# A change to a kernel

A Trainium2 kernel in raw Bass. Each change is traced through the code before it is run; then its result is given, and at the end why.

## The inputs

From the reference program:

~~~python
D_MODEL = 1024
BATCH = 1
SEQ = 256
DEPTH = 2
DEC_BATCH = 8
DEC_SEQ = 1
PAST_LEN = 2048
PAGE_SIZE = 128
D_MIX = D_MODEL
W_A = D_MIX // 4
G_A = 4
CONV_A = 31
W_B = D_MIX // 2
H_B = 4
DH_B = W_B // H_B
CONV_B = 4
MLSTM_CHUNK = 64
W_C = D_MIX // 4
H_C = 4
DH_C = W_C // H_C
CONV_C = 4
RG_C = 8.0
D_IN = 2 * W_A + 2 * W_B + 2 * W_C
SPLITS = [W_A, 2 * W_A, 2 * W_A + W_B, 2 * W_A + 2 * W_B, 2 * W_A + 2 * W_B + W_C]
D_FF = 11 * D_MODEL // 4
N_EXPERTS = 8
TOP_K = 2
D_FF_EXPERT = D_FF // 2
N_DENSE = (DEPTH + 1) // 2
N_MOE = DEPTH // 2
NORM_EPS = 1e-6
LN_EPS = 1e-5
kernel_name = 'hymba_conformer_mlstm_rglru_moe_step'
~~~

The reference program's inputs, by name, type and shape:

~~~text
x_prompt: float32 [1, 256, 1024]
x_sample: float32 [8, 1, 1024]
state_conv_a: float32 [2, 8, 30, 256]
state_conv_b: float32 [2, 8, 3, 512]
state_mlstm_C: float32 [2, 8, 4, 128, 128]
state_mlstm_n: float32 [2, 8, 4, 128]
state_mlstm_m: float32 [2, 8, 4]
state_conv_c: float32 [2, 8, 3, 256]
state_rglru_h: float32 [2, 8, 256]
norm_mix_g: float32 [2, 1024]
w_in: float32 [2, 1024, 2048]
conv_a_w: float32 [2, 31, 256]
conv_a_b: float32 [2, 256]
ln_a_g: float32 [2, 256]
ln_a_b: float32 [2, 256]
conv_b_w: float32 [2, 4, 512]
conv_b_b: float32 [2, 512]
w_q: float32 [2, 4, 128, 128]
w_k: float32 [2, 4, 128, 128]
w_v: float32 [2, 4, 128, 128]
w_ig: float32 [2, 1536, 4]
b_ig: float32 [2, 4]
w_fg: float32 [2, 1536, 4]
b_fg: float32 [2, 4]
gn_b_g: float32 [2, 512]
skip_b: float32 [2, 512]
conv_c_w: float32 [2, 4, 256]
conv_c_b: float32 [2, 256]
w_ra: float32 [2, 4, 64, 64]
b_ra: float32 [2, 256]
w_ix: float32 [2, 4, 64, 64]
b_ix: float32 [2, 256]
lam: float32 [2, 256]
w_out: float32 [2, 1024, 1024]
norm_ffn_g: float32 [2, 1024]
w_gate: float32 [1, 1024, 2816]
w_up: float32 [1, 1024, 2816]
w_down: float32 [1, 2816, 1024]
w_router: float32 [1, 1024, 8]
b_router: float32 [1, 8]
we_gate: float32 [1, 8, 1024, 1408]
we_up: float32 [1, 8, 1024, 1408]
we_down: float32 [1, 8, 1408, 1024]
norm_final_g: float32 [1024]
~~~

## The kernel

This version passes the check below. Parts that the changes do not touch are left out, as marked.

~~~python
from contextlib import ExitStack
import numpy as np
import concourse.bass as bass
from concourse import mybir
F32, F32R, BF16 = mybir.dt.float32, mybir.dt.float32r, mybir.dt.bfloat16
I32, U32 = mybir.dt.int32, mybir.dt.uint32
ALU, ACT, AX = mybir.AluOpType, mybir.ActivationFunctionType, mybir.AxisListType
P = 128
D = 1024
KT = D // P
TP, NB = 256, 8
T = TP + NB
TILES = [(0, P), (P, P), (TP, NB)]
DEPTH = 2
CA, CB, CC = 31, 4, 4
H = 4
# ... lines 17 to 19 left out
EPS, LN_EPS = 1e-6, 1e-5
UNIT = 2048
NRAW, NHI = 6, 3
PB = 512
# ... lines 24 to 46 left out
UNITS = [(n, l, c0, w, ks) for n, l, c0, w, units in GROUPS for ks in units]
# ... lines 48 to 50 left out
FIRST_UNIT = [sum(len(g[4]) for g in GROUPS[:i]) for i in range(len(GROUPS) + 1)]
# ... lines 52 to 54 left out
def freed(g, half=None):
    half = half_of(g) if half is None else half
    return sum(half_of(i) == half for i in range(g + 1))
# ... lines 58 to 62 left out
EU = expert_units()
# ... lines 64 to 68 left out
COLS0 = 272
# ... lines 70 to 75 stand in the diff
    with ctx:
        def sem(name):
            return ctx.enter_context(nc.semaphore(name))
        def sb(name, shape, dt=F32, where=ctx):
            return where.enter_context(nc.sbuf_tensor(name, shape, dt))
# ... lines 81 to 85 left out
        nhi = sb("nhi", [P, KT, T], F32R)
        nlo = sb("nlo", [P, KT, T], F32R)
        ident = sb("ident", [P, P])
        ones = sb("ones", [P, P])
        gmean = sb("gmean", [P, P])
# ... lines 91 to 106 left out
        before = sb("before", [P, P], BF16)
        ones16 = sb("ones16", [P, P], BF16)
# ... lines 109 to 115 stand in the diff
        apad = sb("apad", [P, 2, 30 + T], where=mix)
        ac = sb("ac", [P, 2, T], where=mix)
        sga = sb("sga", [P, 2, T], where=mix)
        xbp = sb("xbp", [P, H, 3 + T], where=mix)
        cb = sb("cb", [P, H, T], where=mix)
        xcp = sb("xcp", [P, 2, 3 + T], where=mix)
        xcv = sb("xcv", [P, 2, T], where=mix)
        gg = sb("gg", [P, 2, T], where=mix)
        ra = sb("ra", [P, 2, T], where=mix)
        ix = sb("ix", [P, 2, T], where=mix)
# ... lines 126 to 140 stand in the diff
        gcol = sb("gcol", [P, H, 2], where=mix)
        gs = sb("gs", [NB, H], where=mix)
        st6 = sb("st6", [P, 3, H, 6], where=mix)
# ... lines 144 to 196 left out
        ps = ctx.enter_context(nc.psum_tensor("ps", [P, 8, PB], F32))
        raw_in = [sem(f"raw_in{i}") for i in range(NRAW)]
        hi_done, lo_done = sem("hi_done"), sem("lo_done")
        used = sem("unit_used")
        free = [sem("half0_free"), sem("half1_free")]
        S = {n: sem(n) for n in (
            "x0_in", "x1_in", "gain_in", "prm_in", "const_done", "lam_exp", "lam_abs", "lam_done",
            "pool_step", "act_step", "dve_step",
            "norm_sq", "norm_ps", "norm_rt", "norm_hi", "norm_lo",
# ... lines 206 to 216 stand in the diff
            "row_out", "col_ps", "col_done", "zero_done", "filled", "xn_done", "xtok_done", "off_done", "sel_done", "tT_hi", "tT_lo", "scattered", "gates_done", "fin_gain",
# ... lines 218 to 229 left out
        def B_(l, r, i, n=1):
            c = l * RB + r
            return prmB[:, i, c:c + n]
# ... lines 233 to 236 left out
        def bank(b, w=PB, p=P):
            return ps[0:p, b, 0:w]
        def token_rows(j, half, m):
# ... lines 240 to 248 stand in the diff
        wt = E[:, :, :].rearrange("p a b -> p (a b)").rearrange("p (j h i) -> p j h i", j=3, h=H)
        block = ctx.enter_context(nc.Block())
        @block.sync
        def _(sp):
# ... lines 253 to 256 left out
            def mixer_weights(l):
                if l > 0:
                    sp.wait_ge(free[0], freed(18))
                    sp.wait_ge(free[1], freed(19))
# ... lines 261 to 303 left out
        def _(pe):
# ... lines 305 to 309 left out
            def route_logits(half):
                if half == 0:
                    pe.wait_ge(S["router_w"], 1)
                pe.wait_ge(free[half], freed(24 + half))
# ... lines 314 to 317 left out
            def route_turns(half):
                pe.wait_ge(free[half], freed(24 + half))
                for j, (t0, m) in enumerate(TILES):
                    for k in range(4):
                        last = pe.transpose(ps[0:m, (4 if half else 1) + j, k * P:(k + 1) * P], xT[:, 4 * half + k, t0:t0 + m], ident[:, :])
                last.then_inc(S["tT_ps"], 1)
# ... lines 324 to 330 stand in the diff
                if before_it is not None:
                    pe.wait_ge(S["norm_rt"], before_it + 1)
                half = half_of(G)
                if freed(G) > 1:
                    pe.wait_ge(free[half], freed(G) - 1)
                for j in range(len(ks)) if units is None else units:
                    u = FIRST_UNIT[G] + j
                    if n is not None:
                        pe.wait_ge(S["norm_hi"], 2 * n + j + 1)
# ... lines 340 to 346 stand in the diff
                            first, end = (j, k) == (0, 0), (j, k) == (len(ks) - 1, len(ks[j]) - 1)
# ... lines 348 to 354 stand in the diff
                        norm(n)
            def conv(b, i, weights, src, state):
                o = bank(b + i, T)
# ... lines 358 to 362 left out
            def gate_weights(l):
                pe.wait_ge(S["mix_w"], 16 * MIX_DMAS * (l + 1))
                pe.wait_ge(S["wk_scaled"], l + 1)
                pe.wait_ge(free[1], freed(20 * l + 1))
# ... lines 367 to 429 left out
            def sample_queries(l, heads_):
# ... lines 431 to 435 left out
                else:
                    pe.wait_ge(S["nq_out"], 2 * l + 1)
# ... lines 438 to 443 left out
            def mixer_scores(l):
                pe.wait_ge(S["E_done"], l + 1)
                pe.wait_ge(S["dec_done"], l + 1)
# ... lines 447 to 463 stand in the diff
                    o = slice((h % 2) * (P + 1), (h % 2 + 1) * (P + 1))
                    pe.matmul(ps[:, 4 + h // 2, o], E[:, h, 0:P], v1[:, 0, h, :], start=True, stop=True)
# ... lines 466 to 469 left out
                last.then_inc(S["num_ps"], 1)
            def mixer_turn_back(l):
                pe.wait_ge(S["h_norm"], l + 1)
                ht = E[:, :, :].rearrange("p a b -> p (a b)").rearrange("p (t c) -> p t c", t=3)
                for h in range(H):
                    for j, (t0, n) in enumerate(TILES):
# ... lines 476 to 498 stand in the diff
                mixer_broadcast(l)
                mixer_keys_turned(l)
# ... lines 501 to 518 stand in the diff
                    group(20 * l + g, nhi, nlo)
                group(20 * l + 2, nhi, nlo, (0,))
                gate_weights(l)
# ... lines 522 to 534 stand in the diff
                if l == 0:
                    for g in range(12):
                        group(6 + g, nhi, nlo)
# ... lines 538 to 564 left out
            def expert(it):
# ... lines 566 to 568 left out
                def into_hidden(c, b):
                    _, g, k0, kt, w = EU[c]
                    ready(c)
                    hi, lo = unit(whi, c, kt, w), unit(low, c, kt, w)
# ... lines 573 to 577 left out
                def down(c):
                    _, g, k0, kt, w = EU[c]
                    ready(c)
                    hi, lo = unit(whi, c, kt, w), unit(low, c, kt, w)
# ... lines 582 to 595 left out
                first = isinstance(it, int) and it == 0
# ... lines 597 to 652 left out
        def _(act):
            steps = [0]
            def step(ins):
                steps[0] += 1
                ins.then_inc(S["act_step"], 1)
            def settle():
                act.wait_ge(S["act_step"], steps[0])
# ... lines 660 to 662 left out
            def hi(u):
                n = UNITS[u][3] * len(UNITS[u][4])
                act.wait_ge(raw_in[u % NRAW], landed(u))
                if u >= NHI:
                    act.wait_ge(used, u - NHI + 1)
                act.activation(whi[:, u % NHI, 0:n], raw[:, u % NRAW, 0:n], ACT.Copy).then_inc(hi_done, 1)
# ... lines 669 to 687 left out
            def layer(l):
                U = FIRST_UNIT[20 * l]
# ... lines 690 to 711 left out
                act.activation(wk, wk, ACT.Copy, scale=float(P) ** -0.5).then_inc(S["wk_scaled"], 1)
# ... lines 713 to 717 left out
                act.activation(gw[:, :, :, 0:H], ps[:, 7, FOLD0:FOLD0 + 4 * H * H].rearrange("p (c g x) -> p c g x", c=2 * H, g=2),
                               ACT.Copy).then_inc(S["gw_done"], 1)
                act.wait_ge(S["cb_ps"], l + 1)
                for i in range(H):
                    last = act.activation(cb[:, i, :], bank(4 + i, T), ACT.Silu, bias=B_(l, 4, i))
# ... lines 723 to 728 stand in the diff
                act.wait_ge(S["gate_f"], 3 * l + 2)
                step(act.activation(rows[:, 2, :], rows[:, 2, :], ACT.Exp, scale=-1.0))
                settle()
                act.activation(rows[:, 2, :], rows[:, 2, :], ACT.Ln, bias=1.0).then_inc(S["gate_ln"], 1)
                act.wait_ge(S["k_ps"], l + 1)
                act.activation(kT[:, :, :], ps[:, 4:8, 0:T], ACT.Copy, scale=float(P) ** -0.5).then_inc(S["k_out"], 1)
                act.wait_ge(S["v_ps"], l + 1)
                act.activation(vT[:, :, :], ps[:, 0:4, 0:T], ACT.Copy).then_inc(S["v_out"], 1)
                act.wait_ge(S["ri_ps"], l + 1)
                for i in range(2):
                    act.activation(ra[:, i, :], bank(4 + i, T), ACT.Sigmoid, bias=C_(l, 5, i)).then_inc(S["ri_done"], 1)
                for i in range(2):
                    act.activation(ix[:, i, :], bank(6 + i, T), ACT.Sigmoid, bias=C_(l, 6, i)).then_inc(S["ri_done"], 1)
# ... lines 742 to 746 left out
                for i in range(2):
                    act.activation(tmp[:, i, :], ra[:, i, :], ACT.Tanh, scale=c8[:, 1, i, l:l + 1]).then_inc(S["rg_act"], 1)
                act.wait_ge(S["rg_act"], 4 * l + 2)
                for i in range(2):
                    act.activation(ra[:, i, :], ra[:, i, :], ACT.Exp, scale=c8[:, 0, i, l:l + 1]).then_inc(S["rg_act"], 1)
                act.wait_ge(S["ct_dve"], 3 * (l + 1))
                act.activation(cols[:, 0:2, 2, :], cols[:, 0:2, 1, :], ACT.Exp, scale=-1.0).then_inc(S["em_done"], 1)
                act.activation(cols[0:NB, 2, 2, :], cols[0:NB, 2, 1, :], ACT.Exp, scale=-1.0).then_inc(S["em_done"], 1)
                act.activation(gs[:, :], cols[0:NB, 2, 0, :], ACT.Exp).then_inc(S["em_done"], 1)
                act.activation(gk[:, 1, :], gk[:, 0, :], ACT.Exp).then_inc(S["em_done"], 1)
                act.wait_ge(S["R_dve"], 3 * (l + 1))
                act.activation(dec[:, :, 0, :], ps[:, 0:4, TP:T], ACT.Exp).then_inc(S["dec_done"], 1)
                for h in range(H):
                    act.activation(E[:, h, 0:TP], E[:, h, 0:TP], ACT.Exp, bias=cols[:, 0, 0, h:h + 1])
# ... lines 761 to 812 stand in the diff
            hi(13)
# ... lines 814 to 818 left out
            for g in range(6):
# ... lines 820 to 822 left out
                act.wait_ge(free[0], freed(6 + 2 * g))
# ... lines 824 to 831 left out
            def expert_hi(it, c):
                _, g, k0, kt, w = EU[c]
# ... lines 834 to 866 left out
            def expert(it):
                first = isinstance(it, int) and it == 0
                def h_(c):
                    if not (first and c < 3):
                        expert_hi(it, c)
# ... lines 872 to 894 left out
                for c in range(10, 15):
                    h_(c)
# ... lines 897 to 904 stand in the diff
# ... lines 905 to 927 left out
        def _(dve):
            steps = [0]
            def step(ins):
                steps[0] += 1
                ins.then_inc(S["dve_step"], 1)
            def settle(back=0):
                dve.wait_ge(S["dve_step"], steps[0] - back)
            def lo(u):
                _, _, _, w, ks = UNITS[u]
                dve.wait_ge(hi_done, u + 1)
                split_low(dve, u, slice(0, len(ks) * w)).then_inc(lo_done, 1)
# ... lines 939 to 1024 left out
            def layer(l):
                U = FIRST_UNIT[20 * l]
# ... lines 1027 to 1034 left out
                lo(U + 3)
                if l == 0:
                    parameters_out()
# ... lines 1038 to 1044 stand in the diff
                dve.wait_ge(S["sga_done"], l + 1)
                dve.wait_ge(free[0], freed(20 * l))
                dve.tensor_tensor(apad[:, :, 30:30 + T], apad[:, :, 30:30 + T], sga[:, :, :], ALU.mult).then_inc(S["apad_done"], 1)
                lo(U + 4)
                lo(U + 5)
                dve.wait_ge(used, U + 4)
                scaled(xbp[:, :, 3:3 + T], 4, 4).then_inc(free[1], 1)
                dve.wait_ge(S["apad_done"], l + 1)
                samples_conv_a(l).then_inc(S["conv_a_done"], 1)
                tmp, sq = rg_temp(0), rg_temp(1)
                def conv_a_taps(part):
                    first, end = TAPS[part:part + 2]
# ... lines 1057 to 1112 left out
                dve.wait_ge(S["nq_out"], 2 * l + 1)
                dve.wait_ge(S["em_done"], 4 * (l + 1))
                eye = ident[0:NB, 0:NB].rearrange("p (o b) -> p o b", o=1).to_broadcast([NB, H, NB])
# ... lines 1116 to 1129 stand in the diff
                settle()
# ... lines 1131 to 1133 left out
                    step(dve.tensor_tensor_scan(xcv[:, i, 0:TP], ra[:, i, 0:TP], ix[:, i, 0:TP], 0.0, ALU.mult, ALU.add))
# ... lines 1135 to 1154 stand in the diff
                    n = TILES[j][1]
                    if j == 2:
                        den, dst = nq[:, :, P], inv[0:n, j, :]
# ... lines 1158 to 1185 left out
                for j, (_, n) in enumerate(TILES):
                    for h in range(H):
# ... lines 1188 to 1240 stand in the diff
                dve.tensor_tensor(xT[:, 4:8, :], xT[:, 4:8, :], ps[:, 4:8, 0:T], ALU.add).then_inc(free[1], 1)
            def expert_lo(it, c):
                _, g, k0, kt, w = EU[c]
                dve.wait_ge(hi_done, it * NU + ND + c + 1)
                split_low(dve, c, slice(0, kt * w)).then_inc(lo_done, 1)
# ... lines 1246 to 1368 left out
            def expert(it):
                first = isinstance(it, int) and it == 0
                def l_(c):
                    if not (first and c < 3):
                        expert_lo(it, c)
# ... lines 1374 to 1379 left out
                def f_low(g, b):
                    w = FGW[g]
                    dve.wait_ge(S["fhi_done"], it * 3 + g + 1)
                    dve.tensor_tensor(flo[:, g % 2, 0:w // P, :], bank(b, w).rearrange("p (k c) -> p k c", k=w // P),
                                      fhi[:, g % 2, 0:w // P, :].bitcast(F32), ALU.subtract).then_inc(S["flo_done"], 1)
# ... lines 1385 to 1393 left out
                for c in range(11, 15):
                    l_(c)
# ... lines 1396 to 1403 stand in the diff
            with dve.Fori(1, NE) as e:
# ... lines 1405 to 1429 left out
        def _(pool):
            steps = [0]
            def step(ins):
                steps[0] += 1
                ins.then_inc(S["pool_step"], 1)
            def settle(back=0):
                pool.wait_ge(S["pool_step"], steps[0] - back)
# ... lines 1437 to 1449 left out
            step(pool.affine_select(out=tri[:, 0, :], in_=tri[:, 0, :], compare_op=ALU.is_ge, fill=NEG, base=0,
# ... lines 1451 to 1456 stand in the diff
            pool.dma_start(brt[:, :], a["b_router"]).then_inc(S["router_in"], 16)
# ... lines 1458 to 1463 left out
            def layer(l):
                if l == 1:
                    pool.wait_ge(free[0], freed(18))
                    pool.wait_ge(free[1], freed(19))
                pool.memset(apad[:, :, 0:30], 0.0).then_inc(S["pads"], 1)
                pool.memset(xbp[:, :, 0:3], 0.0).then_inc(S["pads"], 1)
                pool.memset(xcp[:, :, 0:3], 0.0).then_inc(S["pads"], 1)
# ... lines 1471 to 1476 stand in the diff
                pool.dma_start(Cs[:, :, :, :], a["state_c"][l]).then_inc(S["cs_in"], 16)
# ... lines 1478 to 1482 left out
                pool.memset(v1[:, :, :, P:P + 1], 1.0).then_inc(S["v1_ones"], 1)
                pool.wait_ge(S["q_out"], l + 1)
# ... lines 1485 to 1515 stand in the diff
            layer(0)
# ... lines 1517 to 1522 left out
            for b in range(0, BLOCKS, 5):
                pool.dma_start(xs[b:b + 5].rearrange("b p c -> p b c"), zero[:, :, :].to_broadcast([P, 5, D])).then_inc(S["filled"], 16)
# ... lines 1525 to 1594 left out
    memory = np.concatenate([f["state_mlstm_C"], f["state_mlstm_n"][..., None]], -1)
    out["state_c"] = np.ascontiguousarray(np.transpose(memory, (0, 3, 2, 1, 4)))
    dense = np.zeros((ND, P, UNIT), np.float32)
    for u, (name, l, c0, w, ks) in enumerate(UNITS):
# ... lines 1599 to 1610 left out
def returned(r):
    channels = lambda t: np.moveaxis(t, (1, 2), (3, 2)).reshape(DEPTH, t.shape[3], -1)
    new = {n: channels(r["new_" + n]) for n in "abch"}
    last = lambda n, w: np.concatenate([r["old_" + n], new[n][:, w - 1:, None, :]], 2)
# ... lines 1615 to 1631 left out
~~~

## The check

Each version is built for the chip and then run in the instruction-level simulator with its race detector on. The run must end, and the outputs must be finite and agree with the reference within bounds. A version can fail by a data race, a semaphore race, a deadlock, NaN or inf, wrong values, a read of memory that it has not written, or a refusal by the build. The simulator fills memory that was never written with NaN and refuses most reads of bytes that still belong to an earlier tile. The race detector takes semaphore waits and drains, with what follows from them, as order. Queue order serves between TensorE's matmuls and transposes, except in the row-tile case below; on another engine it does not order a compute instruction's write after an earlier compute instruction's read, whatever the distance. It also counts as data races, when nothing orders them, two engines on one PSUM bank and 32-partition quadrant, reads included; two matmuls from different row tiles of one tiling mode into one bank and quadrant; and two Pool instructions in which different Q7 cores both read or both write the same 16 partitions, the cores being counted from each operand's start partition. A wait on an engine's compute instruction covers its earlier compute instructions. Most reads of SBUF or PSUM bytes last written under another tensor's name are refused, padding included.

## Change 1, to the kernel above

~~~diff
--- before.py
+++ after.py
@@ -70,6 +70,7 @@
 QK0 = 3 * (P + 1)
 FOLD0 = T
 TAPS = (0, 26, 31)
+ROUND, ROWS = (3, 3, 2), 72
 PRM_DMAS, MIX_DMAS, STORES = 5, 4, 7
 def build(nc, a, out):
     ctx = ExitStack()
@@ -109,7 +110,10 @@
         lam_t = sb("lam_t", [P, 6, 4])
         gw = sb("gw", [P, 2 * H, 2, 32])
         spare = sb("spare", [1, 8])
+        own = sb("own", [P, NB])
         mix = ExitStack()
+        with ExitStack() as early:
+            vr0 = sb("vr0", [P, 3, H, P + 2], F32R, where=early)
         qT = sb("qT", [P, H, T], where=mix)
         kT = sb("kT", [P, H, T], where=mix)
         vT = sb("vT", [P, H, T], where=mix)
@@ -126,15 +130,21 @@
         with ExitStack() as early:
             diag = sb("diag", [P, 16, P], where=early)
         ktok = sb("ktok", [P, 3, H * P], where=mix)
+        with ExitStack() as early:
+            vr1 = sb("vr1", [P, 3, H, P + 2], F32R, where=early)
         v1 = sb("v1", [P, 3, H, P + 1], where=mix)
         E = sb("E", [P, H, 384], where=mix)
         Cs = sb("Cs", [P, H, NB, P + 1], where=mix)
         Cp = sb("Cp", [P, H, P + 1], where=mix)
+        with ExitStack() as early:
+            ks = sb("ks", [P, H * P], F32R, where=early)
+            vs = sb("vs", [P, H, P + 2], F32R, where=early)
+            lw = sb("lw", [P, 3, 4, 64], where=early)
         rows = sb("rows", [H, 7, T], where=mix)
         cols = sb("cols", [P, 3, 3, H], where=mix)
         Qm = sb("Qm", [P, H, NB, NB], where=mix)
         dec = sb("dec", [P, H, 1, NB], where=mix)
-        gsm = sb("gsm", [NB, H, NB], where=mix)
+        lv = sb("lv", [P, 3, 4], where=mix)
         vg = sb("vg", [P, H, 2, P + 1], where=mix)
         qk = sb("qk", [NB, H, NB], where=mix)
         gk = sb("gk", [NB, 3, H], where=mix)
@@ -206,11 +216,11 @@
             "pads", "copied", "mix_w", "ga_in", "sga_done", "apad_done", "gg_in", "gg_done", "sz_done",
             "diag_b", "cb_ps", "cb_done", "xcv_done", "v1_ones", "conv_a_done",
             "fold_ps", "gw_done", "wk_scaled", "gw_zero", "ri_ps", "ri_done", "rg_act", "rg_dve", "rg_sqrt", "rg_done",
-            "lna_ps", "lna_xm", "lna_sq", "lna_rt", "lna_inv", "lna_done",
+            "lna_ps", "lna_xm", "lna_sq", "lna_rt", "lna_inv", "lna_wide", "lna_done",
             "q_ps", "k_ps", "v_ps", "q_out", "k_out", "v_out", "g_ps", "gate_f", "gate_ln", "rows_done",
             "kt_ps", "vt_ps", "ktok_done", "v1_done", "ct_dve", "em_done", "R_ps", "R_dve", "E_done", "dec_done",
             "s_ps", "P_done", "gcol_done", "vg_done", "cp_ps", "cp_out", "nq_ps", "nq_out", "num_ps", "var_done", "sd_done", "h_norm", "hT_ps", "sk_done",
-            "cs_in", "gsm_done", "Vm_done", "outer_ps", "cs_new", "cs_out", "Qm_done",
+            "cs_in", "split_hi", "split_lo", "spread", "cs_dec", "outer_ps", "cs_new", "cs_out", "Qm_done",
             "y_f32", "yb_done", "y_hi", "y_lo", "stored", "y_stored",
             "silu_done", "hhi_done", "hlo_done",
             "moe_const", "router_in", "router_w", "lg_ps", "top_done", "gate_exp", "route_done", "rk_ps", "rounds", "tT_ps", "ms_done",
@@ -240,9 +250,10 @@
             return bank((4 if half else 1) + j, PB, m)
         def rg_temp(k):
             return wq[:, :, :, :].rearrange("p a b c -> p (a b c)")[:, 2 * T * k:2 * T * (k + 1)].rearrange("p (i t) -> p i t", i=2)
-        def value_rows(h):
-            t = (kT, qT)[h % 2][0:NB, :, :].rearrange("p a b -> p (a b)")
-            return t[:, 0:NB * (P + 1)]
+        def spread_rows(r):
+            return (vr0, vr1, vr0)[r][0:ROWS, 0:ROUND[r], :, :]
+        def round_of(r):
+            return slice(3 * r, 3 * r + ROUND[r])
         def block_of(t, b):
             return t[bass.ds(b, 1)].rearrange("b p c -> p (b c)")
         nq = Cp[0:NB, :, :]
@@ -324,7 +335,7 @@
             def split_ready(u):
                 pe.wait_ge(hi_done, u + 1)
                 pe.wait_ge(lo_done, u + 1)
-            def group(G, xhi, xlo, units=None):
+            def group(G, xhi, xlo, units=None, tiles=None):
                 _, l, c0, w, ks = GROUPS[G]
                 n = {0: 0, 6: 1, 20: 2}.get(G)
                 before_it = {1: 0, 7: 1, 21: 2}.get(G)
@@ -340,7 +351,7 @@
                         pe.wait_ge(S["norm_lo"], 2 * n + j + 1)
                     split_ready(u)
                     hi, lo = unit(whi, u, len(ks[j]), w), unit(low, u, len(ks[j]), w)
-                    for i in range(w // P):
+                    for i in range(w // P) if tiles is None else tiles:
                         o = bank(4 * half + i, T)
                         for k, kx in enumerate(ks[j]):
                             c = slice(i * P, (i + 1) * P)
@@ -348,7 +359,8 @@
                             pe.matmul(o, hi[:, k, c], xhi[:, kx, :], start=first, stop=False)
                             pe.matmul(o, hi[:, k, c], xlo[:, kx, :], start=False, stop=False)
                             last = pe.matmul(o, lo[:, k, c], xhi[:, kx, :], start=False, stop=end)
-                    last.then_inc(used, 1)
+                    if tiles is None or tiles[-1] == w // P - 1:
+                        last.then_inc(used, 1)
                     if n is not None and j == 0:
                         if G > 0:
                             pe.wait_ge(free[1], freed(G, 1))
@@ -447,17 +459,31 @@
                 for h in range(H):
                     pe.matmul(ps[:, h, 0:TP], kT[:, h, 0:P], qT[:, h, 0:TP], start=True, stop=True)
                     pe.matmul(ps[:, h, TP:384], kT[:, h, P:TP], qT[:, h, P:TP], start=True, stop=True).then_inc(S["s_ps"], 1)
-            def lna(l, step):
-                if step == 0:
-                    pe.wait_ge(S["conv_a_done"], 3 * (l + 1))
-                    pe.wait_ge(S["v1_done"], 3 * (l + 1))
-                else:
-                    pe.wait_ge(S["lna_sq"], l + 1)
+            def lna_mean(l):
+                pe.wait_ge(S["conv_a_done"], 3 * (l + 1))
+                pe.wait_ge(S["v1_done"], 3 * l + 2)
                 for i in range(2):
-                    last = pe.matmul(bank(4 + i, T), gmean[:, :], (ac if step == 0 else sga)[:, i, :], start=True, stop=True)
+                    last = pe.matmul(bank(4 + i, T), gmean[:, :], ac[:, i, :], start=True, stop=True)
+                last.then_inc(S["lna_ps"], 1)
+            def lna_variance(l):
+                pe.wait_ge(S["lna_sq"], l + 1)
+                pe.wait_ge(S["P_done"], l + 1)
+                for j, (t0, n) in enumerate(TILES):
+                    for i in range(2):
+                        c = 4 * j + 2 * i
+                        last = pe.matmul(ps[0:n, j // 2, c:c + 2], sga[:, i, t0:t0 + n], gmean[:, 0:P:64],
+                                         start=(j != 1 and i == 0), stop=(j > 0 and i == 1))
+                last.then_inc(S["lna_ps"], 1)
+            def lna_back(l):
+                pe.wait_ge(S["lna_wide"], 2 * (l + 1))
+                for i in range(2):
+                    for j, (t0, n) in enumerate(TILES):
+                        w = lw[0:n, j, 2 * i:2 * i + 2, :].rearrange("p g c -> p (g c)")
+                        last = pe.matmul(ps[:, 2 + i, t0:t0 + n], w, ident[0:n, 0:n], start=True, stop=True)
                 last.then_inc(S["lna_ps"], 1)
             def mixer_numerator(l):
-                pe.wait_ge(S["lna_rt"], l + 1)
+                pe.wait_ge(S["lna_xm"], l + 1)
+                pe.wait_ge(S["v1_done"], 3 * (l + 1))
                 pe.wait_ge(S["nq_out"], 2 * (l + 1))
                 pe.wait_ge(S["P_done"], l + 1)
                 for h in range(H):
@@ -476,23 +502,25 @@
                         last = pe.transpose(ps[:, 4 + h, t0:t0 + n], ht[0:n, j, h * P:(h + 1) * P], ident[0:n, 0:n])
                 last.then_inc(S["hT_ps"], 1)
             def mixer_prompt_state(l):
-                pe.wait_ge(free[0], freed(20 * l + 3))
                 pe.wait_ge(S["vg_done"], l + 1)
                 for h in range(H):
-                    pe.matmul(ps[:, h, 0:P + 1], ktok[:, 0, h * P:(h + 1) * P], vg[:, h, 0, :], start=True, stop=False)
-                    last = pe.matmul(ps[:, h, 0:P + 1], ktok[:, 1, h * P:(h + 1) * P], vg[:, h, 1, :], start=False, stop=True)
+                    o = ps[:, 4 + h, T:T + P + 1]
+                    pe.matmul(o, ktok[:, 0, h * P:(h + 1) * P], vg[:, h, 0, :], start=True, stop=False)
+                    last = pe.matmul(o, ktok[:, 1, h * P:(h + 1) * P], vg[:, h, 1, :], start=False, stop=True)
                 last.then_inc(S["cp_ps"], 1)
-            def mixer_samples(l):
-                pe.wait_ge(S["cp_out"], l + 1)
-                for h in range(H):
-                    pe.wait_ge(S["Vm_done"], 4 * l + h + 1)
-                    for j in range(3):
-                        n = 12 * l + 3 * h + j
-                        if 3 * h + j >= 4:
-                            pe.wait_ge(S["cs_new"], n - 3)
-                        w = (3 if j < 2 else 2) * (P + 1)
-                        pe.matmul(ps[:, (3 * h + j) % 4, 0:w], ktok[0:NB, 2, h * P:(h + 1) * P],
-                                  value_rows(h)[:, 3 * j * (P + 1):3 * j * (P + 1) + w], start=True, stop=True).then_inc(S["outer_ps"], 1)
+            def sample_outers(l, r, b):
+                pe.wait_ge(S["spread"], 3 * l + r + 1)
+                pe.wait_ge(S["split_lo"], 2 * (l + 1))
+                if r == 0:
+                    pe.wait_ge(S["cp_out"], l + 1)
+                    pe.wait_ge(S["yb_done"], l + 1)
+                elif r == 1:
+                    pe.wait_ge(S["cs_new"], 3 * l + 1)
+                else:
+                    pe.wait_ge(free[0], freed(20 * l + 4))
+                for h in range(H):
+                    last = pe.matmul(bank(b + h, ROUND[r] * (P + 2)), ks[0:ROWS, h * P:(h + 1) * P], spread_rows(r)[:, :, h, :], start=True, stop=True)
+                last.then_inc(S["outer_ps"], 1)
             def mixers(l):
                 mixer_gates(l)
                 mixer_products(l)
@@ -501,18 +529,29 @@
                 sample_queries(l, (0, 1, 2))
                 mixer_values_turned(l)
                 mixer_scores(l)
-                lna(l, 0)
+                lna_mean(l)
                 sample_queries(l, (3,))
-                lna(l, 1)
+                lna_variance(l)
                 mixer_numerator(l)
-                group(20 * l + 3, nhi, nlo)
+                lna_back(l)
+                group(20 * l + 3, nhi, nlo, (0,), (0, 1))
+                pe.wait_ge(S["lna_done"], l + 1)
+                group(20 * l + 3, nhi, nlo, (0,), (2, 3))
+                group(20 * l + 3, nhi, nlo, (1,))
                 mixer_turn_back(l)
                 mixer_prompt_state(l)
-                mixer_samples(l)
                 pe.wait_ge(S["y_hi"], 3 * l + 2)
                 pe.wait_ge(S["y_lo"], 3 * l + 2)
-                pe.wait_ge(S["cs_new"], 12 * (l + 1))
                 group(20 * l + 4, nhi, nlo, (0,))
+                sample_outers(l, 0, 4)
+                pe.wait_ge(S["y_hi"], 3 * (l + 1))
+                pe.wait_ge(S["y_lo"], 3 * (l + 1))
+                group(20 * l + 4, nhi, nlo, (1,), (0, 1))
+                sample_outers(l, 1, 4)
+                group(20 * l + 4, nhi, nlo, (1,), (2, 3))
+                pe.wait_ge(S["cs_new"], 3 * l + 2)
+                group(20 * l + 5, nhi, nlo, (0,))
+                sample_outers(l, 2, 0)
             pe.wait_ge(S["const_done"], 2)
             for l in range(DEPTH):
                 for g in range(2):
@@ -522,13 +561,11 @@
                 conv_b(l)
                 group(20 * l + 2, nhi, nlo, (1,))
                 mixers(l)
-                pe.wait_ge(S["y_hi"], 3 * (l + 1))
-                pe.wait_ge(S["y_lo"], 3 * (l + 1))
-                group(20 * l + 4, nhi, nlo, (1,))
                 if l == 0:
-                    group(5, nhi, nlo)
+                    group(5, nhi, nlo, (1,))
+                    pe.wait_ge(S["cs_new"], 3)
                 else:
-                    group(25, nhi, nlo, (0,))
+                    pe.wait_ge(S["cs_new"], 6)
                     route_logits(0)
                     route_turns(0)
                     group(25, nhi, nlo, (1,))
@@ -723,6 +760,7 @@
                 last.then_inc(S["cb_done"], 1)
                 hi(U + 6)
                 act.wait_ge(S["g_ps"], l + 1)
+                act.wait_ge(S["pads"], 8 * (l + 1))
                 act.activation(rows[:, 1, :], ps[32:32 + H, 4, 0:T], ACT.Identity, bias=bg[:, l, 1:2]).then_inc(S["gate_f"], 1)
                 act.activation(rows[:, 2, :], ps[32:32 + H, 4, 0:T], ACT.Abs, bias=bg[:, l, 1:2]).then_inc(S["gate_f"], 1)
                 act.activation(rows[:, 0, :], ps[0:H, 4, 0:T], ACT.Identity, bias=bg[:, l, 0:1]).then_inc(S["gate_f"], 1)
@@ -761,52 +799,92 @@
                     last = act.activation(E[:, h, TP:384], E[:, h, TP:384], ACT.Exp, bias=cols[:, 1, 0, h:h + 1])
                 last.then_inc(S["E_done"], 1)
                 act.wait_ge(S["nq_ps"], 2 * l + 1)
-                act.activation(nq[:, 0:3, :], ps[0:NB, 7, 0:QK0].rearrange("p (h c) -> p h c", h=3), ACT.Copy)
+                act.wait_ge(S["em_done"], 4 * (l + 1))
+                for h in range(3):
+                    act.activation(nq[:, h, :], ps[0:NB, 7, h * (P + 1):(h + 1) * (P + 1)], ACT.Copy, scale=gk[:, 1, h:h + 1])
                 act.activation(qk[:, :, :], ps[0:NB, 7, QK0:QK0 + H * NB].rearrange("p (h b) -> p h b", h=H), ACT.Copy).then_inc(S["nq_out"], 1)
                 act.wait_ge(S["v1_ones"], l + 1)
                 act.wait_ge(S["vt_ps"], l + 1)
-                for j, (_, n) in enumerate(TILES):
-                    act.activation(v1[0:n, j, :, 0:P], ps[0:n, 4 + j, :].rearrange("p (h c) -> p h c", h=H), ACT.Copy).then_inc(S["v1_done"], 1)
+                for j in range(2):
+                    act.activation(v1[:, j, :, 0:P], ps[:, 4 + j, :].rearrange("p (h c) -> p h c", h=H), ACT.Copy).then_inc(S["v1_done"], 1)
+                act.activation(v1[0:NB, 2, :, P], gs[:, :], ACT.Copy)
+                for h in range(H):
+                    last = act.activation(v1[0:NB, 2, h, 0:P], ps[0:NB, 6, h * P:(h + 1) * P], ACT.Copy, scale=gs[:, h:h + 1])
+                last.then_inc(S["v1_done"], 1)
                 act.wait_ge(S["rg_dve"], l + 1)
                 act.activation(tmp, tmp, ACT.Sqrt).then_inc(S["rg_sqrt"], 1)
                 act.wait_ge(S["lna_xm"], l + 1)
                 act.activation(sga[:, :, :], ac[:, :, :], ACT.Square).then_inc(S["lna_sq"], 1)
                 hi(U + 7)
                 act.wait_ge(S["nq_ps"], 2 * l + 2)
-                act.activation(nq[:, 3, :], ps[0:NB, 7, 0:P + 1], ACT.Copy).then_inc(S["nq_out"], 1)
-                act.wait_ge(S["lna_ps"], 2 * (l + 1))
-                act.activation(sga[:, :, :], ps[:, 4:6, 0:T], ACT.Sqrt, bias=LN_EPS).then_inc(S["lna_rt"], 1)
+                act.activation(nq[:, 3, :], ps[0:NB, 7, 0:P + 1], ACT.Copy, scale=gk[:, 1, 3:4]).then_inc(S["nq_out"], 1)
+                act.wait_ge(S["lna_ps"], 3 * l + 2)
+                act.activation(lv[:, 0:2, :], ps[:, 0, 0:8].rearrange("p (j c) -> p j c", j=2), ACT.Sqrt, bias=LN_EPS).then_inc(S["lna_rt"], 1)
+                act.activation(lv[0:NB, 2, :], ps[0:NB, 1, 8:12], ACT.Sqrt, bias=LN_EPS).then_inc(S["lna_rt"], 1)
+                act.wait_ge(S["R_ps"], l + 1)
+                act.activation(vs[0:NB, :, P + 1], v1[0:NB, 2, :, P], ACT.Copy)
+                act.activation(vs[0:NB, :, 0:P + 1], v1[0:NB, 2, :, :], ACT.Copy).then_inc(S["split_hi"], 1)
+                act.activation(ks[0:NB, :], ktok[0:NB, 2, :], ACT.Copy).then_inc(S["split_hi"], 1)
+                for j, (m, n) in enumerate(((2, P), (1, NB))):
+                    act.wait_ge(S["lna_inv"], 2 * l + j + 1)
+                    planes = slice(2 * j, 2 * j + m)
+                    act.activation(lw[0:n, planes, :, :], lv[0:n, planes, :].rearrange("p j (c o) -> p j c o", o=1).to_broadcast([n, m, 4, 64]), ACT.Copy).then_inc(S["lna_wide"], 1)
                 act.wait_ge(S["gcol_done"], l + 1)
                 act.wait_ge(S["v1_done"], 3 * (l + 1))
                 for h in range(H):
                     for c in range(2):
                         last = act.activation(vg[:, h, c, :], v1[:, c, h, :], ACT.Copy, scale=gcol[:, h, c:c + 1])
                 last.then_inc(S["vg_done"], 1)
+                act.activation(vs[64:64 + NB, :, 0:P + 1], v1[0:NB, 2, :, :], ACT.Copy).then_inc(S["split_hi"], 1)
+                act.activation(ks[32:32 + NB, :], ktok[0:NB, 2, :], ACT.Copy).then_inc(S["split_hi"], 1)
+                hi(U + 8)
+                def spread(r):
+                    for b in range(ROUND[r]):
+                        last = act.activation(spread_rows(r)[:, b, :, :], vs[0:ROWS, :, :].bitcast(F32), ACT.Copy, scale=own[0:ROWS, 3 * r + b:3 * r + b + 1])
+                    last.then_inc(S["spread"], 1)
+                def decay(r, heads_):
+                    for h in heads_:
+                        for b in range(3 * r, 3 * r + ROUND[r]):
+                            last = act.activation(Cs[:, h, b, :], Cs[:, h, b, :], ACT.Copy, scale=dec[:, h, 0, b:b + 1])
+                    if heads_[-1] == H - 1:
+                        last.then_inc(S["cs_dec"], 1)
+                act.wait_ge(S["s_ps"], 4 * (l + 1))
+                act.wait_ge(S["Qm_done"], 4 * (l + 1))
+                act.wait_ge(S["split_hi"], 4 * (l + 1))
+                act.wait_ge(S["split_lo"], 2 * l + 1)
+                spread(0)
+                decay(0, (0, 1))
                 act.wait_ge(S["var_done"], l + 1)
                 act.activation(hr[:, :, :], hr[:, :, :], ACT.Sqrt, bias=LN_EPS).then_inc(S["sd_done"], 1)
                 act.wait_ge(S["gg_in"], l + 1)
                 act.activation(gg[:, :, :], gg[:, :, :], ACT.Gelu_apprx_tanh).then_inc(S["gg_done"], 1)
-                for h in range(H):
-                    last = act.activation(cb[:, h, :], cb[:, h, :], ACT.Copy, scale=B_(l, 6, h))
-                last.then_inc(S["sk_done"], 1)
-                act.wait_ge(free[0], freed(20 * l + 3))
-                act.activation(vT[:, :, :], vT[:, :, :], ACT.Sigmoid).then_inc(S["sz_done"], 1)
-                act.wait_ge(S["cp_ps"], l + 1)
-                act.activation(Cp[:, :, :], ps[:, 0:4, 0:P + 1], ACT.Copy).then_inc(S["cp_out"], 1)
                 act.wait_ge(S["lna_done"], l + 1)
                 for i in range(2):
                     last = act.activation(ac[:, i, :], ac[:, i, :], ACT.Silu, scale=A_(l, 32, i), bias=A_(l, 33, i))
                 last.then_inc(S["y_f32"], 1)
+                for h in range(H):
+                    last = act.activation(cb[:, h, :], cb[:, h, :], ACT.Copy, scale=B_(l, 6, h))
+                last.then_inc(S["sk_done"], 1)
+                act.wait_ge(used, U + 8)
                 act.wait_ge(S["y_f32"], l + 1)
-                act.wait_ge(used, U + 8)
                 act.activation(nhi[:, 0:2, :], ac[:, :, :], ACT.Copy).then_inc(S["y_hi"], 1)
                 act.wait_ge(S["rg_done"], l + 1)
                 act.activation(nhi[:, 6:8, :], gg[:, :, :], ACT.Copy).then_inc(S["y_hi"], 1)
+                hi(U + 9)
+                act.wait_ge(free[0], freed(20 * l + 3))
+                act.activation(vT[:, :, :], vT[:, :, :], ACT.Sigmoid).then_inc(S["sz_done"], 1)
+                act.wait_ge(S["cp_ps"], l + 1)
+                act.wait_ge(S["h_norm"], l + 1)
+                act.activation(Cp[:, :, :], ps[:, 4:8, T:T + P + 1], ACT.Copy).then_inc(S["cp_out"], 1)
+                decay(0, (2, 3))
                 act.wait_ge(S["yb_done"], l + 1)
                 act.activation(nhi[:, 2:6, :], cb[:, :, :], ACT.Copy).then_inc(S["y_hi"], 1)
-                hi(U + 8)
-                hi(U + 9)
+                spread(1)
+                decay(1, (0, 1, 2, 3))
                 hi(U + 10)
+                decay(2, (0, 1, 2, 3))
+                act.wait_ge(S["outer_ps"], 3 * l + 1)
+                spread(2)
                 hi(U + 11)
             layer(0)
             hi(12)
@@ -897,8 +975,8 @@
                 f_high(1, 7)
                 silu(2, 11)
                 h_(15)
+                h_(16)
                 f_high(2, 2)
-                h_(16)
                 h_(17)
                 if not first:
                     act.wait_ge(S["y_out"], it * 16)
@@ -1038,7 +1116,7 @@
                 dve.wait_ge(used, U + 2)
                 if l == 1:
                     conv_b_diagonals(l)
-                dve.wait_ge(S["pads"], 6 * l + 3)
+                dve.wait_ge(S["pads"], 8 * l + 3)
                 settle()
                 scaled(sga[:, :, :], 2, 2).then_inc(S["ga_in"], 1)
                 scaled(apad[:, :, 30:30 + T], 0, 2).then_inc(free[0], 1)
@@ -1116,14 +1194,12 @@
                 step(dve.tensor_tensor(qk[:, :, :], qk[:, :, :], eye, ALU.mult))
                 settle()
                 step(dve.tensor_reduce(gk[:, 2, :], qk[:, :, :], AX.X, ALU.add))
-                settle()
-                step(dve.tensor_tensor(gk[:, 2, :], gk[:, 2, :], gs[:, :], ALU.mult))
                 dve.wait_ge(S["gcol_done"], l + 1)
                 for h in range(H):
                     dve.wait_ge(S["s_ps"], 4 * l + h + 1)
                     last = dve.tensor_tensor(E[:, h, :], E[:, h, :], ps[:, h, 0:384], ALU.mult)
                 last.then_inc(S["P_done"], 1)
-                dve.wait_ge(S["lna_ps"], 2 * l + 1)
+                dve.wait_ge(S["lna_ps"], 3 * l + 1)
                 dve.tensor_tensor(ac[:, :, :], ac[:, :, :], ps[:, 4:6, 0:T], ALU.subtract).then_inc(S["lna_xm"], 1)
                 dve.wait_ge(S["rg_sqrt"], l + 1)
                 step(dve.tensor_tensor(ix[:, :, :], ix[:, :, :], tmp, ALU.mult))
@@ -1135,20 +1211,27 @@
                 settle(2)
                 step(dve.tensor_tensor(xcv[:, :, TP:T], xcv[:, :, TP:T], ix[:, :, TP:T], ALU.add))
                 lo(U + 7)
+                for k in range(2):
+                    dve.wait_ge(S["lna_rt"], 2 * l + k + 1)
+                    v = lv[:, 0:2, :] if k == 0 else lv[0:NB, 2, :]
+                    dve.reciprocal(v, v).then_inc(S["lna_inv"], 1)
                 dve.wait_ge(S["nq_out"], 2 * (l + 1))
-                for h in range(H):
-                    step(dve.tensor_scalar(nq[:, h, :], nq[:, h, :], gk[:, 1, h:h + 1], None, ALU.mult))
                 dve.wait_ge(S["v1_done"], 3 * (l + 1))
-                settle(3)
-                for h in range(H):
-                    settle(3)
+                settle()
+                for h in range(H):
                     step(dve.scalar_tensor_tensor(nq[:, h, :], v1[0:NB, 2, h, :], gk[:, 2, h:h + 1], nq[:, h, :], ALU.mult, ALU.add))
+                dve.wait_ge(S["split_hi"], 4 * l + 1)
+                dve.tensor_tensor(vs[32:32 + NB, :, 0:P + 1], v1[0:NB, 2, :, :], vs[0:NB, :, 0:P + 1].bitcast(F32), ALU.subtract).then_inc(S["split_lo"], 1)
+                dve.wait_ge(S["split_hi"], 4 * l + 2)
+                dve.tensor_tensor(ks[64:64 + NB, :], ktok[0:NB, 2, :], ks[0:NB, :].bitcast(F32), ALU.subtract).then_inc(S["split_lo"], 1)
+                dve.wait_ge(S["lna_ps"], 3 * (l + 1))
+                dve.tensor_tensor(ac[:, :, :], ac[:, :, :], ps[:, 2:4, 0:T], ALU.mult).then_inc(S["lna_done"], 1)
                 ht = E[:, :, :].rearrange("p h c -> p (h c)").rearrange("p (t c) -> p t c", t=3)
                 def numerators(j, h):
                     if j == 2:
                         return nq[:, h, :]
                     return ps[:, 4 + 2 * j + h // 2, (h % 2) * (P + 1):(h % 2 + 1) * (P + 1)]
-                dve.wait_ge(S["pads"], 6 * (l + 1))
+                dve.wait_ge(S["pads"], 8 * (l + 1))
                 settle()
                 dve.wait_ge(S["num_ps"], l + 1)
                 for j in (2, 0, 1):
@@ -1188,53 +1271,48 @@
                         last = dve.tensor_scalar(ht[0:n, j, h * P:(h + 1) * P], numerators(j, h)[:, 0:P], mv[0:n, j, h, 0:1], hr[0:n, j, h:h + 1],
                                                  ALU.subtract, ALU.mult)
                 last.then_inc(S["h_norm"], 1)
-                dve.wait_ge(S["lna_rt"], l + 1)
-                dve.reciprocal(sga[:, :, :], sga[:, :, :]).then_inc(S["lna_inv"], 1)
                 dve.wait_ge(S["gg_done"], l + 1)
                 dve.tensor_tensor(gg[:, :, :], gg[:, :, :], xcv[:, :, :], ALU.mult).then_inc(S["rg_done"], 1)
+                lo(U + 8)
                 dve.wait_ge(used, U + 8)
                 dve.wait_ge(S["v_out"], l + 1)
                 scaled(vT[:, :, :], 0, 4).then_inc(free[0], 1)
-                dve.wait_ge(S["hT_ps"], l + 1)
-                dve.wait_ge(S["sk_done"], l + 1)
-                for h in range(H):
-                    step(dve.scalar_tensor_tensor(cb[:, h, :], bank(4 + h, T), B_(l, 5, h), cb[:, h, :], ALU.mult, ALU.add))
-                settle()
-                dve.wait_ge(S["sz_done"], l + 1)
-                dve.tensor_tensor(cb[:, :, :], cb[:, :, :], vT[:, :, :], ALU.mult).then_inc(S["yb_done"], 1)
                 dve.wait_ge(S["y_hi"], 3 * l + 1)
                 dve.tensor_tensor(nlo[:, 0:2, :], ac[:, :, :], nhi[:, 0:2, :].bitcast(F32), ALU.subtract).then_inc(S["y_lo"], 1)
                 dve.wait_ge(S["y_hi"], 3 * l + 2)
                 dve.tensor_tensor(nlo[:, 6:8, :], gg[:, :, :], nhi[:, 6:8, :].bitcast(F32), ALU.subtract).then_inc(S["y_lo"], 1)
-                def sample_states(first, end):
-                    for n in range(first, end):
-                        h, j = n // 3, n % 3
-                        dve.wait_ge(S["outer_ps"], 12 * l + n + 1)
-                        for b in range(3 * j, min(3 * j + 3, NB)):
-                            o = (b % 3) * (P + 1)
-                            last = dve.scalar_tensor_tensor(Cs[:, h, b, :], Cs[:, h, b, :], dec[:, h, 0, b:b + 1], ps[:, n % 4, o:o + P + 1],
-                                                            ALU.mult, ALU.add)
-                        last.then_inc(S["cs_new"], 1)
-                sample_states(0, 4)
+                lo(U + 9)
+                dve.wait_ge(S["hT_ps"], l + 1)
+                dve.wait_ge(S["cp_out"], l + 1)
+                dve.wait_ge(S["sk_done"], l + 1)
+                for h in range(H):
+                    step(dve.scalar_tensor_tensor(cb[:, h, :], bank(4 + h, T), B_(l, 5, h), cb[:, h, :], ALU.mult, ALU.add))
+                settle()
+                dve.wait_ge(S["sz_done"], l + 1)
+                dve.tensor_tensor(cb[:, :, :], cb[:, :, :], vT[:, :, :], ALU.mult).then_inc(S["yb_done"], 1)
                 dve.wait_ge(S["y_hi"], 3 * l + 3)
                 dve.tensor_tensor(nlo[:, 2:6, :], cb[:, :, :], nhi[:, 2:6, :].bitcast(F32), ALU.subtract).then_inc(S["y_lo"], 1)
-                lo(U + 8)
-                sample_states(4, 8)
-                lo(U + 9)
-                sample_states(8, 12)
+                def sample_states(r, b):
+                    dve.wait_ge(S["cs_dec"], 3 * l + r + 1)
+                    dve.wait_ge(S["outer_ps"], 3 * l + r + 1)
+                    new = ps[:, b:b + H, 0:ROUND[r] * (P + 2)].rearrange("p h (b c) -> p h b c", b=ROUND[r])[:, :, :, 0:P + 1]
+                    dve.tensor_tensor(Cs[:, :, round_of(r), :], Cs[:, :, round_of(r), :], new, ALU.add).then_inc(S["cs_new"], 1)
+                sample_states(0, 4)
                 lo(U + 10)
+                sample_states(1, 4)
                 lo(U + 11)
                 dve.wait_ge(used, U + 10)
                 dve.tensor_tensor(xT[:, 0:4, :], xT[:, 0:4, :], ps[:, 0:4, 0:T], ALU.add).then_inc(free[0], 1)
                 if l == 0:
                     lo(12)
+                    sample_states(2, 0)
                     lo(13)
                 else:
                     expert_lo(0, 0)
+                    sample_states(2, 0)
                     expert_lo(0, 1)
                     dve.wait_ge(S["moe_const"], 5)
                     dve.wait_ge(S["stored"], 16 * STORES * DEPTH)
-                    dve.wait_ge(S["cs_out"], 16 * DEPTH)
                     dve.wait_ge(S["tT_ps"], 1)
                     token_statistics(0)
                 dve.wait_ge(used, U + 12)
@@ -1396,8 +1474,8 @@
                 f_low(1, 7)
                 product(2, 13)
                 l_(15)
+                l_(16)
                 f_low(2, 2)
-                l_(16)
                 l_(17)
                 turned_low(it + 1)
             expert(0)
@@ -1451,6 +1529,10 @@
                                     pattern=[[1, P]], channel_multiplier=-1))
             step(pool.affine_select(out=eye8[:, :, :], in_=eye8[:, :, :], compare_op=ALU.not_equal, fill=1.0, base=0,
                                     pattern=[[1, NB], [-1, NB]], channel_multiplier=0))
+            settle()
+            step(pool.tensor_tensor(own[:, :], ident[:, 0:NB], ident[:, 32:32 + NB], ALU.add))
+            settle()
+            step(pool.tensor_tensor(own[:, :], own[:, :], ident[:, 64:64 + NB], ALU.add))
             settle()
             pool.memset(rstd[:, 0, 0:1], 0.0).then_inc(S["const_done"], 1)
             pool.dma_start(wrt[:, :, :], a["w_route"]).then_inc(S["router_in"], 16)
@@ -1471,6 +1553,8 @@
                 pool.memset(hr[:, :, :], 1.0).then_inc(S["pads"], 1)
                 pool.memset(mv[:, :, :, :], 1.0).then_inc(S["pads"], 1)
                 pool.memset(inv[:, :, :], 1.0).then_inc(S["pads"], 1)
+                pool.memset(ks[0:ROWS, :].bitcast(F32), 0.0).then_inc(S["pads"], 1)
+                pool.memset(vs[0:ROWS, :, :].bitcast(F32), 0.0).then_inc(S["pads"], 1)
                 if l == 0:
                     pool.memset(gw[:, :, :, :], 0.0).then_inc(S["gw_zero"], 1)
                 pool.wait_ge(S["apad_done"], l + 1)
@@ -1485,31 +1569,13 @@
                 for h in range(H):
                     qs = qT[:, h, TP:T].rearrange("p (o b) -> p o b", o=1).to_broadcast([P, NB, NB])
                     pool.tensor_tensor(Qm[:, h, :, :], qs, eye8[:, :, :], ALU.mult).then_inc(S["Qm_done"], 1)
-                pool.wait_ge(S["em_done"], 4 * (l + 1))
-                pool.tensor_tensor(gsm[:, :, :], ident[0:NB, 0:NB].rearrange("p (o b) -> p o b", o=1).to_broadcast([NB, H, NB]),
-                                   gs[:, :].rearrange("p (h o) -> p h o", o=1).to_broadcast([NB, H, NB]), ALU.mult).then_inc(S["gsm_done"], 1)
-                pool.wait_ge(S["gsm_done"], l + 1)
-                pool.wait_ge(S["v1_done"], 3 * (l + 1))
-                pool.wait_ge(S["num_ps"], l + 1)
-                pool.wait_ge(S["Qm_done"], 4 * (l + 1))
-                pool.wait_ge(S["ktok_done"], 3 * (l + 1))
-                for h in range(H):
-                    if h == 2:
-                        pool.wait_ge(S["lna_inv"], l + 1)
-                        pool.tensor_tensor(ac[:, :, :], ac[:, :, :], sga[:, :, :], ALU.mult).then_inc(S["lna_done"], 1)
-                    if h >= 2:
-                        pool.wait_ge(S["outer_ps"], 12 * l + 3 * (h - 1))
-                    pool.tensor_tensor(value_rows(h).rearrange("p (b c) -> p b c", b=NB),
-                                       v1[0:NB, 2, h, :].rearrange("p (o c) -> p o c", o=1).to_broadcast([NB, NB, P + 1]),
-                                       gsm[:, h, :].rearrange("p (b o) -> p b o", o=1).to_broadcast([NB, NB, P + 1]),
-                                       ALU.mult).then_inc(S["Vm_done"], 1)
                 pool.wait_ge(S["cp_out"], l + 1)
                 pool.dma_start(out["new_p"][l], Cp[:, :, :]).then_inc(S["stored"], 16)
                 pool.dma_start(out["m_p"][l], cols[P - 1:P, 1, 1, :]).then_inc(S["stored"], 16)
                 pool.dma_start(out["m_s"][l], cols[0:NB, 2, 1, :]).then_inc(S["stored"], 16)
                 pool.wait_ge(S["rg_done"], l + 1)
                 pool.dma_start(out["new_h"][l], xcv[:, :, 255:264]).then_inc(S["stored"], 16)
-                pool.wait_ge(S["cs_new"], 12 * (l + 1))
+                pool.wait_ge(S["cs_new"], 3 * (l + 1))
                 pool.dma_start(out["new_s"][l], Cs[:, :, :, :]).then_inc(S["cs_out"], 16)
                 pool.wait_ge(S["stored"], 16 * STORES * (l + 1))
                 pool.wait_ge(S["cs_out"], 16 * (l + 1))
~~~

### Trace

1. Hunks in order.
- Constants `ROUND`, `ROWS`.
- New `own`. Early tensors `vr0` (under qT/kT), `vr1` (under v1 and the head of E), `ks`/`vs`/`lw` (under rows). `gsm` becomes `lv`.
- Semaphores: `lna_wide`, `split_hi`, `split_lo`, `spread`, `cs_dec` in; `gsm_done`, `Vm_done` out.
- `group` gains `tiles`; `used` rises only with the last tile.
- PE: `lna` becomes mean (banks 4-5), variance (banks 0-1), back (banks 2-3). Prompt state moves to banks 4-7 at column T. `sample_outers` runs three rounds. Order of groups 3 to 5 changes.
- ACT: `pads` wait, scaling of nq and v1 tile 2, splits, spreads, decays, new order; experts' `h_(16)` earlier.
- DVE: shorter nq, lna product, `sample_states` in three rounds, the `cs_out` wait gone; `l_(16)` earlier.
- Pool: `own`, two more `pads` memsets, the Vm block gone, `cs_new` target 3 per layer.

2. Aliased sizes. `vr0` takes 3·4·130·4 = 6240 bytes against qT+kT = 8448. `vr1` takes 6240 bytes against v1 = 6192, so it runs 48 bytes past v1, into E. `ks`+`vs`+`lw` = 2048+2080+3072 = 7200, inside rows' 7·264·4 = 7392; cols is untouched. Persistent growth is 32 bytes, so space needs no sum.

3. Are all bytes of `ks` and `vs` written under their own names? Pool zeroes rows 0:72 of both. ACT then waits `pads` ≥ 8(l+1) and writes rows on partitions 0-3, spoiling those. Later ACT rewrites `vs[0:NB, :, P + 1]`, `vs[0:NB, :, 0:P + 1]` and `ks[0:NB, :]`, every byte of partitions 0-7. Partitions 8-71 keep zeros or receive the copies at 32 and 64. Closed. The old rows must be dead: ACT waits `R_ps` first, which covers earlier PE readers; whether a hidden line reads rows later is not visible. Pool's memset starts all at partition 0, so cores agree.

4. Arithmetic of the split: k rows are (hi, hi, lo), v rows (hi, lo, hi), giving hi·hi + hi·lo + lo·hi. `own[p, b]` is 1 for p = b, 32+b, 64+b, made by two adds with settles between. `spread` for b fills one sample's block; ROUND 3, 3, 2 covers samples 0-2, 3-5, 6-7. v1 tile 2 now carries gs in every column, column P included, so dropping gs from `gk[:, 2, :]` balances. The arithmetic agrees.

5. ACT reads v1 tile 2 for `vs` without a wait on the third `v1_done`. Is that read unordered after ACT's own writes? The Square with `lna_sq` stands after those writes; PE waits `lna_sq` in `lna_variance`, and ACT waits `lna_ps` ≥ 3l+2 before the copies. A wait on the Square covers earlier ACT work. Closed. ktok has no direct wait; values are turned in banks 4-6, and the lines that would carry `ktok_done` are left out.

6. `lv` and `lw`. Bank 0 columns 0-7: only j=0, i=0 starts; the other three find cleared bits and overwrite, as the Trainium skill's PSUM page states for a matmul without `first_mm`. Bank 1 columns 8-11 start at j=2, i=0. Planes are 4j+2i+g, matching `lw[0:n, j, 2 * i:2 * i + 2, :]`. Counts per layer: `lna_rt` 2, `lna_inv` 2, `lna_wide` 2, `lna_ps` 3. Every target fits. Banks 0-3 held scores, read before `P_done`, which variance awaits.

7. Group 3 tiles 0,1 write banks 0,1 while DVE may read banks 2,3 for `lna_done`: different banks. ACT's reads of banks 0,1 precede `lna_wide`, which PE awaited. Tiles 2,3 wait `lna_done`. `first` and `end` depend on j and k, so each tile has its own start. `used` rises once per unit.

8. Numerators rewrite banks 4-7. They wait `lna_xm` (4,5 read), `v1_done` 3(l+1) (6 read), `nq_out` 2(l+1) (7 read). Closed by those three waits.

9. Prompt state shares banks 4-7 with the turned hT. Could ACT's Cp read or PE's write meet DVE's read? DVE now has `dve.wait_ge(S["cp_out"], l + 1)` after `hT_ps`; cp_out follows cp_ps. `start=True` clears bits, not hT's data. Cp overlays nq: ACT waits `h_norm`. No collision.

10. Aliases of `vr0`, `vr1`. Spread 0 waits `s_ps` 4(l+1) (PE done with qT, kT) and `Qm_done` 4(l+1) (Pool done with qT). Spread 1 comes after `yb_done`, hence after `hT_ps` (E) and DVE's v1 reads; ACT's own v1 reads are covered through `cp_ps` and `split_hi` 4(l+1). Spread 2 reuses `vr0` after `outer_ps` 3l+1. All 130 columns are written. Closed.

11. Cs. Decay overwrites what `sample_queries` read; ACT waited `nq_ps` 2l+2. dec was written by ACT, and the route `dec_done`, PE, `s_ps` orders it. DVE waits `cs_dec` and `outer_ps` per round. Outer round 0 uses 390 columns of banks 4-7 after `cp_out` and `yb_done`; round 1 waits `cs_new` 3l+1; group 5 waits 3l+2; round 2 uses banks 0-3 after `free[0]`, freed(20l+4). Group 6 in layer 0 and the router in layer 1 follow `cs_new` 3 and 6. The DVE add has three free dimensions and one PSUM input, which is legal.

12. Deadlock walk, taking two units per group as the `used` targets suggest. hi(U+8) needs used U+6: group 2. hi(U+9) needs U+7: group 3's first unit, which needs `lna_done`, already awaited by ACT. DVE lo(U+9) precedes the hT work; ACT issues hi(U+9) before sz. hi(U+10) needs U+8, hi(U+11) needs U+9: group 4's first unit, which of the y counts asks only 3l+2. DVE's sample_states(1) needs spread 1 and round 0's `cs_new`, both earlier. In layer 0 lo(12) needs used 10; sample_states(2) needs spread(2), issued before hi(U+11); hi(13) needs 11, met by `group(20 * l + 5, nhi, nlo, (0,))`. No cycle.

13. Expert order: h_(16) needs unit 13 used. If units 16 and 17 are the last down units, 13 does not need `f_high(2, 2)`. `expert_units` is left out, but `product(2, 13)` already puts 0-13 before the third group's product. No cycle shows.

14. The removed `dve.wait_ge(S["cs_out"], 16 * DEPTH)`: does `token_statistics(0)`, or a later engine, overwrite Cs while the new_s DMA reads it? Pool keeps its own `cs_out` wait. The tensors that reuse the mix memory are left out, so nothing printed shows a write into Cs; a remaining risk of a race.

15. Weighing. The riskiest new accesses are the rewritten alias bytes of `vr1` over v1 and E, closed by `act.wait_ge(S["yb_done"], l + 1)`, and the shared banks 4-7, closed by DVE's `cp_out` wait. No printed line yields a fault; the dropped `cs_out` wait is the main doubt. The forecast is a pass.

Verdict before the run: it passes the check (chance of passing: 70 in 100).

### Result

The version passed the check. It also gave the right result on a Trainium2 chip.

## Why change 1 passed

A near version read memory that it had not written, or went out of bounds:

~~~text
RuntimeError: Attempt to read data for sbuf tensor vs (id: 59) accessed memory that's potentially conflicting with
  - rows (line 81, 
~~~

From that version to this one:

~~~diff
--- before.py
+++ after.py
@@ -823,4 +823,5 @@
                 act.activation(lv[0:NB, 2, :], ps[0:NB, 1, 8:12], ACT.Sqrt, bias=LN_EPS).then_inc(S["lna_rt"], 1)
                 act.wait_ge(S["R_ps"], l + 1)
+                act.activation(vs[0:NB, :, P + 1], v1[0:NB, 2, :, P], ACT.Copy)
                 act.activation(vs[0:NB, :, 0:P + 1], v1[0:NB, 2, :, :], ACT.Copy).then_inc(S["split_hi"], 1)
                 act.activation(ks[0:NB, :], ktok[0:NB, 2, :], ACT.Copy).then_inc(S["split_hi"], 1)
@@ -1283,5 +1284,5 @@
                 lo(U + 9)
                 dve.wait_ge(S["hT_ps"], l + 1)
-                dve.wait_ge(S["cp_ps"], l + 1)
+                dve.wait_ge(S["cp_out"], l + 1)
                 dve.wait_ge(S["sk_done"], l + 1)
                 for h in range(H):
~~~

The place that could most easily have broken is the padding column of `vs`. `vs` is [P, H, P + 2] and lies over `rows`; ACT's gate lines write `rows` on partitions 0-3 after Pool's zeroing of `vs` (ACT first waits `pads` at 8 * (l + 1)). Those bytes then belong to `rows`. The copy into `vs[0:NB, :, 0:P + 1]` rewrites columns 0 to 128 only, while `spread` reads `vs[0:ROWS, :, :]`, all 130 columns. The added `act.activation(vs[0:NB, :, P + 1], v1[0:NB, 2, :, P], ACT.Copy)` rewrites column 129 under the right name. Its value is never used: `sample_states` takes `0:P + 1`.

The near version lacks that line, and its message names a read of `vs` conflicting with `rows`, which fits the first hunk. The deciding rule is the check's: most reads of SBUF or PSUM bytes last written under another tensor's name are refused, padding included.

The near version also had DVE wait `cp_ps` instead of `cp_out`. Without `cp_out`, DVE's read of `bank(4 + h, T)` and ACT's read of `ps[:, 4:8, T:T + P + 1]` could meet in one bank and quadrant, which the Trainium skill's PSUM page calls a collision. The message shown does not cover that; not run separately.

The trace in hindsight. Step 3 decided it: it singled out `vs[0:NB, :, P + 1]`, the spoiled partitions 0-3 and the zeros left on the others. Step 9 found the other differing line and its `cp_out` wait.

Recounted: 6240, 8448, 6192, 7200, 7392 and 390 hold.

Step 5 left ktok's order to left-out lines; step 12 assumed two units per group; step 13 rested on the left-out `expert_units`; step 14 on left-out tensors over the mix memory. The pass settles for the simulator that these gave no race or deadlock, the dropped `cs_out` wait included. Step 15 ranked the `vr1` alias and that wait above the padding column, though step 3 had closed the column by the right line.

To carry over. When a tensor is laid over another whose owner writes after the zeroing, check that every byte that the old owner then writes and a later read spans, padding columns included, is rewritten under the new name after the old owner's last write.
